# A change to a kernel

A Trainium2 kernel in raw Bass for eight cores. Each change is traced through the code before it is run; then its result is given, and at the end why.

## The inputs

From the reference program:

~~~python
D_MODEL = 1024
BATCH = 8
SEQ = 2048
DEPTH = 2
N_MIXERS = 2
GMLP_CHUNK = 128
GMLP_WIDTH = 2 * D_MODEL
GMLP_GROUPS = 8
GMLP_GROUP_DIM = GMLP_WIDTH // GMLP_GROUPS
N_HEADS = 8
HEAD_DIM = D_MODEL // N_HEADS
MOBA_BLOCK = 256
MOBA_TOPK = 3
MOBA_QCHUNK = 16
ROPE_THETA = 10000.0
D_FF = 2816
CONV_WIDTH = 3
EPS = 1e-6
NEG_INF = -1e30
N_A_LAYERS = (DEPTH + 1) // 2
N_B_LAYERS = DEPTH // 2
def setup_inputs(seed: int = 0) -> dict:
    key = jax.random.key(seed)
    ks = jax.random.split(key, 16)
    f32 = jnp.float32
    nrm = lambda k, shape, s: jax.random.normal(k, shape, f32) * s
    return {
        "x": nrm(ks[0], (BATCH, SEQ, D_MODEL), 1.0),
        "mix_norm": 1.0 + nrm(ks[1], (DEPTH, D_MODEL), 0.05),
        "a_w_in": nrm(ks[2], (N_A_LAYERS, D_MODEL, 2 * GMLP_WIDTH), D_MODEL ** -0.5),
        "a_v_gain": 1.0 + nrm(ks[3], (N_A_LAYERS, GMLP_WIDTH), 0.05),
        "a_w_s": nrm(ks[4], (N_A_LAYERS, GMLP_GROUPS, GMLP_CHUNK, GMLP_CHUNK), GMLP_CHUNK ** -0.5),
        "a_b_s": 1.0 + nrm(ks[5], (N_A_LAYERS, GMLP_GROUPS, GMLP_CHUNK), 0.1),
        "a_w_out": nrm(ks[6], (N_A_LAYERS, GMLP_WIDTH, D_MODEL), GMLP_WIDTH ** -0.5),
        "b_w_qkv": nrm(ks[7], (N_B_LAYERS, D_MODEL, 3 * D_MODEL), D_MODEL ** -0.5),
        "b_w_o": nrm(ks[8], (N_B_LAYERS, D_MODEL, D_MODEL), D_MODEL ** -0.5),
        "ffn_norm": 1.0 + nrm(ks[9], (DEPTH, D_MODEL), 0.05),
        "ffn_w_up": nrm(ks[10], (DEPTH, D_MODEL, 2 * D_FF), D_MODEL ** -0.5),
        "ffn_conv_w": nrm(ks[11], (DEPTH, CONV_WIDTH, 2 * D_FF), CONV_WIDTH ** -0.5),
        "ffn_conv_b": nrm(ks[12], (DEPTH, 2 * D_FF), 0.02),
        "ffn_w_down": nrm(ks[13], (DEPTH, D_FF, D_MODEL), D_FF ** -0.5),
        "final_norm": 1.0 + nrm(ks[14], (D_MODEL,), 0.05),
    }
~~~

## The kernel

This version passes the check below. Parts that the changes do not touch are left out, as marked.

~~~python
import numpy as np
import concourse.bass as bass
import concourse.mybir as mybir
from concourse.bass_utils import run_bass_kernel_spmd
F32 = mybir.dt.float32
BF16 = mybir.dt.bfloat16
I32 = mybir.dt.int32
AF = mybir.ActivationFunctionType
ALU = mybir.AluOpType
AX = mybir.AxisListType
D = 1024
SEQ = 2048
# ... lines 13 to 16 left out
BIG = 3.0e38
SLOTS = 4
# ... lines 19 to 55 left out
class Signal:
    def __init__(self, nc, name, steps, by=1):
        self.sem = nc.alloc_semaphore(name)
        self.at = {step: by * (n + 1) for n, step in enumerate(steps)}
        self.last = by * len(self.at)
NORMS = (0, 2, 1, 3, 4)
HALVES = range(2)
# ... lines 63 to 74 stand in the diff
SQ_SLOT = {k: n % 4 for n, k in enumerate(k for k in SQ if k[0] != 3)}
SQ_BEFORE = {k: m for m, k in zip([k for k in SQ if k[0] != 3], [k for k in SQ if k[0] != 3][4:])}
for _tt in TILES:
    for _c in CHUNKS:
# ... lines 79 to 81 left out
NT = [(g, tt) for g in NORMS for tt in TILES]
# ... lines 83 to 90 left out
STEPS = [(t, n) for t in TILES for n in range(2 * t + 2)]
NS = len(STEPS)
# ... lines 93 to 100 stand in the diff
ROPES = sorted(ROPE, key=ROPE.get)
def first_col(t, n):
# ... lines 103 to 107 left out
def chunks_in(h, i):
    if h == 7:
        return []
    first = i + sum(STEPS[k][1] == 0 for k in range(i))
    return [first, first + 1] if STEPS[i][1] == 0 else [first]
# ... lines 113 to 115 left out
def extras_in(h, i):
# ... lines 117 to 122 left out
        x.append(("out", h, 0))
    if i == 8:
# ... lines 125 to 131 stand in the diff
    if h == 7 and i in OUT_IN_LAST:
        tt, a, b = OUT_IN_LAST[i]
        x += [("wo", 1, tt, dc) for dc in range(a, b)]
    if h == 7 and i in (9, 15):
        x.append(("stat", 0 if i == 9 else 1))
    return x
def extras_behind(h):
    if h % 4 != 3:
        return []
# ... lines 141 to 158 stand in the diff
def bank_done_before(h, i):
    t, n = STEPS[i]
# ... lines 161 to 170 left out
def slab_order():
    seq = []
    for half in HALVES:
# ... lines 174 to 181 left out
    for h in HEADS:
# ... lines 183 to 188 left out
def build_nc():
    nc = bass.Bass("TRN2", target_bir_lowering=False)
# ... lines 191 to 199 left out
    def alloc(name, shape, dt, at=None):
        n = 2 if dt == BF16 else 4
        for s_ in shape[1:]:
            n *= s_
        off = sb_off[0] if at is None else at
        off = (off + 63) // 64 * 64
        assert off + n <= SB_LIMIT, (name, off, n)
        t = nc.alloc_sbuf_tensor_at(name, list(shape), dt, offset=off)
        if at is None:
            sb_off[0] = off + n
        return t
    hT = alloc("hT", [128, 8, SEQ], F32)
    yT = alloc("yT", [128, 8, SEQ], BF16)
# ... lines 213 to 217 left out
    wsb_at = (sb_off[0] + 63) // 64 * 64
# ... lines 219 to 223 left out
    km32 = alloc("km32", [128, 8], F32)
    kmb = alloc("kmb", [128, 8], BF16)
# ... lines 226 to 258 left out
    qT, kT, vh = [], [], []
    set_at = sb_off[0]
    for s_ in range(2):
        qT.append(alloc("qT%d" % s_, [128, SEQ], BF16))
        kT.append(alloc("kT%d" % s_, [128, SEQ], BF16))
# ... lines 264 to 270 stand in the diff
    sb_off[0] = conv_at
    kf = alloc("kf", [128, 640], F32, at=conv_at)
    pT = [alloc("pT%d" % i, [128, 2, 512], BF16) for i in range(2)] + [pT2]
    r1 = alloc("r1", [128, 2, 512], F32)
# ... lines 275 to 278 left out
    mrep3.append(alloc("mrep3_1", [128, 3, 512], BF16))
    late = cst_at + 4 * C_WS
# ... lines 281 to 287 stand in the diff
    negb = alloc("negb", [128, 8, 8], F32, at=small_at + 512)
    elig = alloc("elig", [128, 8, 8], BF16, at=small_at + 768)
    nm = alloc("nm", [128, 8, 8], BF16, at=small_at + 896)
# ... lines 291 to 298 left out
    def sig(name, steps, by=1):
        return Signal(nc, name, steps, by)
    SLABS = slab_order()
    SLAB_AT = {key: i for i, key in enumerate(SLABS)}
# ... lines 303 to 313 left out
    iota_done = sig("iota_done", ["io_f", "pcol", "tpos", "cm", "blk"])
# ... lines 315 to 317 left out
    masks_set = sig("masks_set", ["cm", "elig", "negb", "ones_v0", "ones_v1"])
    table = sig("table", ["freq", "sin", "cos"])
    sq_act = sig("sq_act", [k for k in SQ if act_squares(*k)])
    sq_dve = sig("sq_dve", [k for k in SQ if not act_squares(*k)])
# ... lines 322 to 329 stand in the diff
    WO = [(half, dc, tt) for half in HALVES for dc, tt in WO_ORDER[half]]
    v_mm, v_gelu, v_sq = sig("v_mm", VB), sig("v_gelu", VB), sig("v_sq", VB)
    ssq_zero, ss_sum, rv_sqrt, rv_ok = (sig(n, HALVES) for n in ("ssq_zero", "ss_sum", "rv_sqrt", "rv_ok"))
    v_scaled = sig("v_scaled", [(half, ch) for half in HALVES for ch in CHUNKS])
# ... lines 334 to 337 left out
    DN_ORDER = [[(dc, tt) for dc in CHUNKS for tt in TILES], tile_by_tile(TILES)]
# ... lines 339 to 345 left out
    HU = [(h, u) for h in HEADS for u in units_of(h)]
    ST = [(h, i) for h in HEADS for i in range(NS)]
    OB = [(h, t, x) for h in HEADS for t in TILES for x in range(2)]
    OT = [(h, t) for h in HEADS for t in TILES]
    WB = [(hg, tt, dc) for hg in range(2) for tt in TILES for dc in CHUNKS]
    unit_mm = sig("unit_mm", HU)
# ... lines 352 to 359 stand in the diff
    p_own = sig("p_own", [(h, i) for h, i in ST if STEPS[i][1] >= 2 * STEPS[i][0]])
# ... lines 361 to 365 left out
    for half in HALVES:
# ... lines 367 to 378 left out
    for h in HEADS:
# ... lines 380 to 384 left out
    def wait_h(e, g, tt, c):
        if g == 0:
            e.wait_ge(x_in[tt, c // 4].sem, x_in[tt, c // 4].last)
# ... lines 388 to 393 left out
    def ts(tt):
        return slice(tt * 512, (tt + 1) * 512)
    def gain(g, c):
        return cst[:, C_GAIN + g * 8 + c:C_GAIN + g * 8 + c + 1]
# ... lines 398 to 403 left out
    def bank_of(*user):
        return a_bank[BANK[user]]
    scale = float(128 ** -0.5)
    def pe_sums(e, g, tt, cs):
        bank = bank_of("stat", tt)[:, :] if g == 3 else pb[STAT[g][tt % 2]]
        for c in cs:
            if c == 0 and g == 3:
                pe_take(e, "stat", tt)
            elif c == 0 and tt >= 2:
                e.wait_ge(rs_ln.sem, rs_ln.at[g, tt - 2])
            if act_squares(g, tt, c):
                e.wait_ge(sq_act.sem, sq_act.at[g, tt, c])
            else:
                e.wait_ge(sq_dve.sem, sq_dve.at[g, tt, c])
            if (g, tt, c) == (0, 0, 0):
                e.wait_ge(setup.sem, setup.at["ones"])
# ... lines 420 to 429 stand in the diff
            for kh in range(2):
# ... lines 431 to 434 left out
            for ch in CHUNKS:
                t0, i = half * 1024 + ch * 128, vb * 8 + ch
                if half == 0 and vb == 0 and ch % 4 == 0:
                    pe_sums(e, 0, ch // 4, CHUNKS)
                if half == 0 and vb in (2, 3) and ch == 0:
                    pe_sums(e, 0, vb, CHUNKS)
                if half == 1 and (vb, ch) == (0, 2):
                    pe_sums(e, 2, 0, (7,))
                    pe_sums(e, 2, 1, (7,))
# ... lines 444 to 447 left out
                for k in CHUNKS:
# ... lines 449 to 453 left out
                    mm = e.matmul(pb[i % 6], lhsT=yT[:, k, t0:t0 + 128], rhs=wv[k // 4][:, k % 4, :], start=k == 0, stop=k == 7)
                mm.then_inc(v_mm.sem, 1)
    def pe_gmlp_u(e, half, p):
        fc, tt = p // 2, p % 2
# ... lines 458 to 465 left out
        for k in CHUNKS:
            mm = e.matmul(pb[p % 4], lhsT=wu[:, k, :], rhs=yT[:, k, ts(half * 2 + tt)], start=k == 0, stop=k == 7)
        mm.then_inc(u_mm.sem, 1)
    def pe_gmlp_mix(e, half, q):
        fc, tt = q // 2, q % 2
# ... lines 471 to 483 left out
    def pe_gmlp_out(e, half):
        for m, (dc, tt) in enumerate(WO_ORDER[half]):
# ... lines 486 to 493 left out
            wo = wt[:, 0:2048].rearrange("p (k c) -> p k c", k=16)
# ... lines 495 to 498 left out
            for k in range(16):
                mm = e.matmul(pb[m % 6], lhsT=wo[:, k, :], rhs=uT[:, k, ts(tt)], start=k == 0, stop=k == 15)
            mm.then_inc(wo_mm.sem, 1)
            if half == 0 and dc >= 1:
                pe_sums(e, 2, tt, (dc - 1,))
            if half == 1 and dc >= 4:
                for back, c in SUMS_BEHIND[dc]:
                    if tt >= back:
                        pe_sums(e, 2, 2 + tt - back, (c,))
    def pe_gmlp(e):
        for half in HALVES:
# ... lines 510 to 515 left out
    def pe_ffn(e, l):
        g = 2 + l
        for G in range(2):
            for j in range(11):
# ... lines 520 to 522 left out
                for tt in TILES:
                    n = 4 * j + tt
                    for b, w in enumerate("gu"):
# ... lines 526 to 532 left out
                        for k in CHUNKS:
                            if G == 0 and j == 0 and b == 0:
                                pe_wait_y(e, g, tt, k)
# ... lines 536 to 542 stand in the diff
                    if tt == 0:
                        e.wait_ge(wx_landed[dc - 4].sem, wx_landed[dc - 4].at[l])
# ... lines 545 to 554 left out
                for k in range(11):
                    mm = e.matmul(pb[banks[m % len(banks)]], lhsT=wd[:, k, :], rhs=actT[:, k, ts(tt)], start=k == 0, stop=k == 10)
                mm.then_inc(dn_mm.sem, 1)
                if G == 1 and dc >= 4:
                    for back, c in SUMS_BEHIND[dc]:
                        if tt >= back:
                            pe_sums(e, 1 if l == 0 else 4, tt - back, (c,))
    def pe_take(e, *user):
        before = BEFORE[user]
        if before is None:
            last = DN_ORDER[1][28 + BANK[user]]
            e.wait_ge(dn_add.sem, dn_add.at[(0, 1, *last)])
            return
        what, at = before[0], before[1:]
        if what == "unit" and at[1] < 8:
            e.wait_ge(r1_ok.sem, r1_ok.at[at])
        elif what == "unit":
            e.wait_ge(vh_ok.sem, vh_ok.at[at])
        elif what == "gate":
            e.wait_ge(gate.sem, gate.at[at[0], "gm"])
        elif what == "flip":
            e.wait_ge(mrow_ok.sem, mrow_ok.at[at[0]])
        elif what == "out":
            e.wait_ge(at_ok.sem, at_ok.at[at])
        elif what == "stat":
            e.wait_ge(rs_ln.sem, rs_ln.at[3, at[0]])
# ... lines 581 to 593 stand in the diff
            pe_take(e, "unit", h, u)
        if kind == "v":
            wvh = slab("Wvh%d" % h)[0][:, 0:1024].rearrange("p (k c) -> p k c", k=8)
            for c4 in range(2 * half, 2 * half + 2):
                tch = tt * 4 + c4
                for k in CHUNKS:
                    mm = e.matmul(bank[:, c4 * 128:(c4 + 1) * 128], lhsT=yT[:, k, tch * 128:(tch + 1) * 128], rhs=wvh[:, k, :],
                                  start=k == 0, stop=k == 7)
        else:
            wqk = slab("Wqk%d" % h)[0][:, 0:2048].rearrange("p (k b c) -> p k b c", k=8, b=2)
            for k in range(4 * half, 4 * half + 4):
                if h == 0 and kind == "k":
                    pe_wait_y(e, 1, tt, k)
                mm = e.matmul(bank[:, :], lhsT=wqk[:, k, "qk".index(kind), :], rhs=yT[:, k, ts(tt)], start=k == 0, stop=k == 7)
        if half == 1:
            mm.then_inc(unit_mm.sem, 1)
    def pe_gate(e, h):
        pe_take(e, "gate", h)
        e.wait_ge(km_ok.sem, km_ok.at[h])
        for a in range(8):
            mm = e.matmul(bank_of("gate", h)[:, a * 8:(a + 1) * 8], lhsT=qT[h % 2][:, (8 + a) * 128:(9 + a) * 128], rhs=kmb[:, :],
                          start=True, stop=True)
        mm.then_inc(gate_mm.sem, 1)
    def pe_flip_mask(e, h):
        pe_take(e, "flip", h)
        e.wait_ge(gate.sem, gate.at[h, "nm"])
        rows = bank_of("flip", h)[0:8, :].bitcast(BF16)
        for a in range(8):
            mm = e.transpose(rows[:, a * 128:(a + 1) * 128], nm[:, a, :], ident[:, :])
        mm.then_inc(flip_mm.sem, 1)
# ... lines 624 to 630 left out
    def pe_wo(e, hg, tt, dc):
        wt, landed, value = slab("Wob%d_%d" % (hg, dc // 4))
        wo = wt[:, (dc % 4) * 512:(dc % 4 + 1) * 512].rearrange("p (k c) -> p k c", k=4)
# ... lines 634 to 637 left out
        pe_take(e, "wo", hg, tt, dc)
        for k in range(4):
            mm = e.matmul(bank_of("wo", hg, tt, dc)[:, :], lhsT=wo[:, k, :], rhs=attnT[:, k, ts(tt)], start=k == 0, stop=k == 3)
        mm.then_inc(wb_mm.sem, 1)
    def pe_extra(e, what, *at):
        if what == "gate":
            pe_gate(e, *at)
        elif what == "flip":
            pe_flip_mask(e, *at)
# ... lines 647 to 660 stand in the diff
            kt = 2 * n + j
            mm = e.matmul(pair[g % 2][:, j, c0:512], lhsT=kT[s][:, kt * 128:(kt + 1) * 128],
                          rhs=qT[s][:, t * 512 + c0:(t + 1) * 512], start=True, stop=True)
        mm.then_inc(score_mm.sem, 1)
    def pe_pv(e, h, i):
# ... lines 666 to 669 left out
        elif n >= 2 * t:
            e.wait_ge(p_own.sem, p_own.at[h, i])
# ... lines 672 to 675 left out
        for x in range(2):
# ... lines 677 to 679 left out
            for j in range(2):
                kt = 2 * n + j
                for qi in range(2):
                    ql = 2 * x + qi
                    if kt <= 4 * t + ql:
                        mm = e.matmul(o_bank[x][:, qi * O_STEP:qi * O_STEP + 129], lhsT=p[:, j, ql * 128:(ql + 1) * 128],
# ... lines 686 to 695 stand in the diff
            pe_score(e, 0, i)
        for h in HEADS:
            for i in range(NS):
# ... lines 699 to 701 left out
                for c in chunks_in(h, i):
                    pe_chunk(e, h + 1, c)
                for extra in extras_in(h, i):
# ... lines 705 to 711 stand in the diff
    def act_square(e, g, tt, c):
        wait_h(e, g, tt, c)
        square_slot_free(e, g, tt, c)
        e.activation(out=(sqb3 if g == 3 else sqb)[:, SQ_SLOT[g, tt, c], :], in_=hT[:, c, ts(tt)], func=AF.Square).then_inc(sq_act.sem, 1)
    def rs_of(g, tt):
        return (rs3 if g == 3 else rs)[:, tt % 2, :]
    def act_rsqrt(e, g, tt):
        e.wait_ge(stat_mm.sem, stat_mm.at[g, tt, 7])
        if (g, tt) == (0, 0):
            e.wait_ge(setup.sem, setup.at["eps"])
# ... lines 722 to 732 stand in the diff
        e.activation(out=rs_of(g, tt), in_=rs_of(g, tt), func=AF.Exp, scale=-0.5).then_inc(rs_ok.sem, 1)
    def act_gmlp(e):
        for c in (0, 2, 4, 6):
            act_square(e, 0, 0, c)
        act_rsqrt(e, 0, 0)
        for half in HALVES:
            e.wait_ge(ssq_zero.sem, ssq_zero.at[half])
            for vb in range(4):
                for ch in CHUNKS:
                    if half == 0 and (vb, ch) in ((0, 4), (2, 0), (3, 0)):
                        act_rsqrt(e, 0, max(1, vb))
                    if half == 1 and (vb, ch) == (0, 2):
                        act_rsqrt(e, 2, 0)
                        act_rsqrt(e, 2, 1)
                    e.wait_ge(v_mm.sem, v_mm.at[half, vb, ch])
                    if half == 1 and vb == 0 and ch in (0, 6):
                        e.wait_ge(tab_out[ch // 6].sem, tab_out[ch // 6].last)
# ... lines 750 to 752 left out
                    e.activation(out=junk[:, :], in_=v, func=AF.Square, accum_out=ssq[:, ch, vb:vb + 1]).then_inc(v_sq.sem, 1)
            e.wait_ge(ss_sum.sem, ss_sum.at[half])
            e.activation(out=rv[:, :], in_=ss[:, :], func=AF.Sqrt, scale=1.0 / 2048, bias=epst[:, :]).then_inc(rv_sqrt.sem, 1)
            for p in range(32):
                fc, tt = p // 2, p % 2
                e.wait_ge(u_mm.sem, u_mm.at[half, fc, tt])
                e.activation(out=uT[:, fc, ts(tt)], in_=pb[p % 4], func=AF.Gelu_apprx_tanh).then_inc(u_gelu.sem, 1)
            if half == 0:
                e.wait_ge(setup.sem, setup.at["sign"])
                e.activation(out=s_pcol[:, 2:3], in_=s_pcol[:, 2:3], func=AF.Exp, scale=-float(np.log(ROPE_THETA)) / 64.0).then_inc(table.sem, 1)
                for c in CHUNKS:
# ... lines 764 to 768 left out
            else:
                for c in CHUNKS:
                    act_square(e, 2, 2, c)
                act_rsqrt(e, 2, 2)
                for c in CHUNKS:
                    act_square(e, 2, 3, c)
                act_rsqrt(e, 2, 3)
# ... lines 776 to 778 left out
    def act_ffn(e, l):
        for G in range(2):
            for n in range(44):
                j, tt, i = n // 4, n % 4, (44 * G + n) % R
                jj, c0 = G * 11 + j, 2 + 512 * (n % 4)
                for b, w, a, t, chunk in ((0, "g", ag, tg, jj), (1, "u", au, tu, 22 + jj)):
# ... lines 785 to 790 left out
                    e.activation(out=a[:, c0:c0 + 512], in_=bank[:, :], func=AF.Copy).then_inc(evac.sem, 1)
# ... lines 792 to 795 left out
                    e.activation(out=t[:, i, :], in_=bank[:, :], func=AF.Identity, scale=cw(l, chunk, 2), bias=cb(l, chunk)).then_inc(evac.sem, 1)
# ... lines 797 to 799 left out
        for tt in TILES:
            for c in CHUNKS:
                act_square(e, 1 if l == 0 else 4, tt, c)
            act_rsqrt(e, 1 if l == 0 else 4, tt)
# ... lines 804 to 807 left out
    def act_unit(e, h, u):
        kind, tt = UNITS[u]
        if kind == "v":
# ... lines 811 to 816 stand in the diff
        if g == 0:
            e.wait_ge(masks_set.sem, masks_set.at["negb"])
        if g >= 3:
            e.wait_ge(pv_mm.sem, pv_mm.at[(g - 3) // NS, (g - 3) % NS])
        e.activation(out=pT[g % 3][:, :, c0:512], in_=pair[g % 2][:, :, c0:512], func=AF.Exp, scale=scale).then_inc(p_exp.sem, 1)
    def act_turned(e, h, t):
# ... lines 823 to 825 left out
        e.activation(out=attnT[:, h % 4, ts(t)], in_=bank_of("out", h, t)[:, :].bitcast(BF16)[:, 0:512], func=AF.Copy).then_inc(at_ok.sem, 1)
    def act_squares_of(e, extras):
        for extra in extras:
            if extra[0] == "wo" and extra[1] == 1 and act_squares(3, extra[2], extra[3]):
                act_square(e, 3, extra[2], extra[3])
    def act_attn(e):
        for u in units_of(0):
            act_unit(e, 0, u)
        for i in range(AHEAD):
            act_exp(e, 0, i)
        for h in HEADS:
            for i in range(NS):
                ahead = step_ahead(h, i, AHEAD)
                if ahead:
# ... lines 840 to 846 stand in the diff
                    if extra[0] == "out":
                        act_turned(e, *extra[1:])
                if h == 7 and i in (10, 16):
                    act_rsqrt(e, 3, 0 if i == 10 else 1)
            if h == 7:
                act_squares_of(e, extras_in(7, NS - 1))
# ... lines 853 to 861 stand in the diff
        e.tensor_single_scalar(out=ident[:, :], in_=io_f[:, 0:128], scalar=0.0, op=ALU.is_equal).then_inc(setup.sem, 1)
        e.memset(ones[:, :], 1.0).then_inc(setup.sem, 1)
        e.memset(epst[:, :], EPS).then_inc(setup.sem, 1)
        e.tensor_single_scalar(out=msk[:, :], in_=io_f[:, 0:128], scalar=0.0, op=ALU.is_ge).then_inc(setup.sem, 1)
        e.wait_ge(iota_done.sem, iota_done.at["pcol"])
        e.tensor_single_scalar(out=s_pcol[:, 1:2], in_=s_pcol[:, 0:1], scalar=64.0, op=ALU.is_ge).then_inc(setup.sem, 1)
        e.wait_ge(setup.sem, setup.at["half"])
        e.scalar_tensor_tensor(out=s_pcol[:, 2:3], in0=s_pcol[:, 1:2], scalar=-64.0, in1=s_pcol[:, 0:1], op0=ALU.mult,
                               op1=ALU.add).then_inc(setup.sem, 1)
        e.tensor_scalar(out=s_pcol[:, 3:4], in0=s_pcol[:, 1:2], scalar1=-2.0, scalar2=1.0, op0=ALU.mult, op1=ALU.add).then_inc(setup.sem, 1)
    def dve_mixing_weights(e):
        e.wait_ge(setup.sem, setup.at["msk"])
        e.wait_ge(cst_in[1].sem, cst_in[1].last)
        e.tensor_tensor(out=wsb[:, :, :], in0=cst[:, C_WS:C_WS + 1024].rearrange("p (g t) -> p g t", g=8),
                        in1=msk[:, :].unsqueeze(1).to_broadcast([128, 8, 128]), op=ALU.mult).then_inc(setup.sem, 1)
    def dve_angle(e, w, n):
# ... lines 878 to 880 left out
        if n == 0:
            if w == "sin":
                e.wait_ge(iota_done.sem, iota_done.at["tpos"])
                e.wait_ge(table.sem, table.at["freq"])
            e.tensor_scalar(out=dst[:, :], in0=s_kf[:, :], scalar1=s_pcol[:, 2:3], scalar2=0.0 if w == "sin" else float(np.pi / 2),
                            op0=ALU.mult, op1=ALU.add).then_inc(angle.sem, 1)
            return
        e.wait_ge(angle.sem, angle.at["cos", 0] if (w, n) == ("sin", 1) else angle.at["sin", 5] if n == 1 else angle.at[w, n - 1])
        if n == 1:
            e.tensor_scalar(out=s_ktmp[:, :], in0=dst[:, :], scalar1=float(1.0 / (2 * np.pi)), scalar2=None, op0=ALU.mult).then_inc(angle.sem, 1)
        elif n == 2:
            e.tensor_copy(out=s_kf[:, :], in_=s_ktmp[:, :]).then_inc(angle.sem, 1)
        elif n in (3, 4):
            e.scalar_tensor_tensor(out=dst[:, :], in0=s_kf[:, :], scalar=-c1 if n == 3 else -c2, in1=dst[:, :], op0=ALU.mult,
# ... lines 895 to 897 left out
    def dve_sign(e):
        e.wait_ge(table.sem, table.at["sin"])
        e.tensor_scalar(out=s_sin[:, :], in0=s_sin[:, :], scalar1=s_pcol[:, 3:4], scalar2=None, op0=ALU.mult).then_inc(angle.sem, 1)
    def dve_square(e, g, tt, c):
        if act_squares(g, tt, c):
            return
        wait_h(e, g, tt, c)
        square_slot_free(e, g, tt, c)
        e.tensor_tensor(out=(sqb3 if g == 3 else sqb)[:, SQ_SLOT[g, tt, c], :], in0=hT[:, c, ts(tt)], in1=hT[:, c, ts(tt)],
# ... lines 907 to 914 stand in the diff
            e.scalar_tensor_tensor(out=hT[:, c, ts(tt)] if g == 4 else yT[:, c, ts(tt)], in0=hT[:, c, ts(tt)], scalar=gain(g, c),
                                   in1=rs_of(g, tt), op0=ALU.mult, op1=ALU.mult).then_inc(y_dve.sem, 1)
    def dve_mixed(e, half, q):
        fc, tt = q // 2, q % 2
# ... lines 919 to 922 left out
        e.scalar_tensor_tensor(
# ... lines 924 to 926 left out
            in1=cst[:, C_BB + gr * 128:C_BB + (gr + 1) * 128].unsqueeze(1).to_broadcast([128, 4, 128]),
            op0=ALU.mult, op1=ALU.add).then_inc(t1_ok.sem, 1)
        e.wait_ge(t1_ok.sem, t1_ok.at[half, fc, tt])
        e.wait_ge(u_gelu.sem, u_gelu.at[half, fc, tt])
        e.tensor_tensor(out=uT[:, fc, ts(tt)], in0=t1[:, tt, :], in1=uT[:, fc, ts(tt)], op=ALU.mult).then_inc(us_ok.sem, 1)
    def dve_gmlp(e):
        e.memset(ssq[:, :, :], 0.0).then_inc(ssq_zero.sem, 1)
        for tt in TILES:
            for c in CHUNKS:
                dve_square(e, 0, tt, c)
            dve_y(e, 0, tt, CHUNKS)
            if tt == 2:
                dve_mixing_weights(e)
        for half in HALVES:
            if half == 1:
                e.wait_ge(ss_sum.sem, ss_sum.at[0])
                e.memset(ssq[:, :, :], 0.0).then_inc(ssq_zero.sem, 1)
                dve_y(e, 2, 0, CHUNKS)
                dve_y(e, 2, 1, CHUNKS)
            e.wait_ge(v_sq.sem, v_sq.at[half, 3, 7])
            e.reduce_sum(out=ss[:, :], in_=ssq[:, :, :], axis=AX.X).then_inc(ss_sum.sem, 1)
# ... lines 948 to 950 left out
            for ch in CHUNKS:
                e.tensor_scalar(out=vtm[:, ch, :], in0=vtm[:, ch, :], scalar1=rv[:, ch:ch + 1], scalar2=None, op0=ALU.mult).then_inc(v_scaled.sem, 1)
            for q in range(32):
                dve_mixed(e, half, q)
            for m, (dc, tt) in enumerate(WO_ORDER[half]):
                gs = ts(half * 2 + tt)
                e.wait_ge(wo_mm.sem, wo_mm.at[half, dc, tt])
                e.tensor_tensor(out=hT[:, dc, gs], in0=pb[m % 6], in1=hT[:, dc, gs], op=ALU.add).then_inc(wo_add.sem, 1)
# ... lines 959 to 962 left out
                if half == 1 and tt == 1 and dc >= 5:
                    dve_y(e, 2, 2, {5: (0, 1, 2), 6: (3, 4, 5), 7: (6, 7)}[dc])
    def dve_ffn(e, l):
        dve_y(e, 2 + l, 3, CHUNKS)
# ... lines 967 to 969 left out
        for G in range(2):
            for n in range(44):
                i, c0, jj = (44 * G + n) % R, 2 + 512 * (n % 4), G * 11 + n // 4
                for k in (1, 0):
                    for w, a, t, chunk in (("g", ag, tg, jj), ("u", au, tu, 22 + jj)):
# ... lines 975 to 979 left out
                        e.scalar_tensor_tensor(out=t[:, i, :], in0=a[:, lo:lo + 512], scalar=cw(l, chunk, k), in1=t[:, i, :],
                                               op0=ALU.mult, op1=ALU.add).then_inc(tap.sem, 1)
# ... lines 982 to 985 left out
            for m, (dc, tt) in enumerate(DN_ORDER[G]):
                e.wait_ge(dn_mm.sem, dn_mm.at[l, G, dc, tt])
                e.tensor_tensor(out=hT[:, dc, ts(tt)], in0=pb[banks[m % len(banks)]], in1=hT[:, dc, ts(tt)], op=ALU.add).then_inc(dn_add.sem, 1)
                if G == 1 and dc == 4 and tt >= 2:
                    dve_y(e, 1 if l == 0 else 4, tt - 2, (6, 7))
                if G == 1 and dc >= 5 and tt >= 1:
                    dve_y(e, 1 if l == 0 else 4, tt - 1, {5: (0, 1), 6: (2, 3), 7: (4, 5)}[dc])
        dve_y(e, 1 if l == 0 else 4, 2, (6, 7))
        if l == 1:
            dve_y(e, 4, 3, CHUNKS)
    def dve_gate(e, l, G, n):
        i = (44 * G + n) % R
        e.wait_ge(gate_gelu.sem, gate_gelu.at[l, G, n])
        e.wait_ge(tap.sem, tap.at[l, G, n, "u0"])
# ... lines 1000 to 1006 stand in the diff
        e.wait_ge(masks_set.sem, masks_set.at["elig"])
        e.tensor_scalar(out=negb[:, :, :], in0=elig[:, :, :], scalar1=-1.0, scalar2=1e30, op0=ALU.add, op1=ALU.mult).then_inc(masks_set.sem, 1)
        for s in range(2):
            e.memset(vh[s][:, :, 128:130], 1.0).then_inc(masks_set.sem, 1)
    def dve_rope(e, h, u):
        k, cols = ROPE[h, u], ts(UNITS[u][1])
        e.wait_ge(unit_mm.sem, unit_mm.at[h, u])
        if k == 0:
            e.wait_ge(cos_in.sem, cos_in.last)
            e.wait_ge(sin_in.sem, sin_in.last)
        if k >= 2:
            e.wait_ge(rope_ok.sem, rope_ok.at[ROPES[k - 2]])
        e.tensor_tensor(out=r2[0:64, k % 2, :], in0=bank_of("unit", h, u)[64:128, :], in1=sinT[64:128, cols], op=ALU.mult).then_inc(r2_ok.sem, 1)
        e.tensor_tensor(out=r2[64:128, k % 2, :], in0=bank_of("unit", h, u)[0:64, :], in1=sinT[0:64, cols], op=ALU.mult).then_inc(r2_ok.sem, 1)
        e.tensor_tensor(out=r1[:, k % 2, :], in0=bank_of("unit", h, u)[:, :], in1=cosT[:, cols], op=ALU.mult).then_inc(r1_ok.sem, 1)
# ... lines 1022 to 1032 stand in the diff
            e.wait_ge(masks_set.sem, masks_set.at["negb"])
# ... lines 1034 to 1048 stand in the diff
            e.wait_ge(mask_out.sem, mask_out.at[h - 1])
        e.tensor_copy(out=mrow[:, :], in_=bank_of("flip", h)[0:8, :].bitcast(BF16)).then_inc(mrow_ok.sem, 1)
    def dve_masks(e, h, i):
# ... lines 1052 to 1060 stand in the diff
                mask_in = mask_in2 if t == 2 else mask_in3
                e.wait_ge(mask_in.sem, mask_in.at[h])
# ... lines 1063 to 1067 left out
            e.tensor_tensor(out=p[:, :, a:b], in0=p[:, :, a:b], in1=rows.unsqueeze(1).to_broadcast([128, 2, b - a]),
                            op=ALU.min).then_inc(p_sel.sem, 1)
    def dve_normalize(e, h, t, x):
        last = STEPS.index((t, 2 * t + x))
        e.wait_ge(pv_mm.sem, pv_mm.at[h, last])
# ... lines 1073 to 1080 left out
        e.tensor_tensor(out=an[:, t % 2, x, :, :], in0=tiles[:, :, 0:128], in1=rec[:, x, :].unsqueeze(2).to_broadcast([128, 2, 128]),
                        op=ALU.mult).then_inc(an_ok.sem, 1)
    def dve_wo(e, hg, tt, dc):
# ... lines 1084 to 1086 left out
        e.tensor_tensor(out=hT[:, dc, ts(tt)], in0=bank_of("wo", hg, tt, dc)[:, :], in1=hT[:, dc, ts(tt)], op=ALU.add).then_inc(wb_add.sem, 1)
    def dve_extra(e, what, *at):
        if what == "gate":
            dve_gates(e, *at)
        elif what == "flip":
# ... lines 1092 to 1099 stand in the diff
            if n == 0:
                dve_y(e, 1, 3, CHUNKS)
# ... lines 1102 to 1104 left out
        for h in HEADS:
            for i in range(NS):
                done = bank_done_before(h, i)
                if done and not (h == 4 and i == 0):
                    dve_normalize(e, *done)
                after = step_ahead(h, i, 1)
                if after:
# ... lines 1112 to 1128 stand in the diff
            while issued[0] < min(SLAB_AT[key] + 1 + ahead, len(SLABS)):
                i = issued[0]
                name = SLABS[i][0]
                o, ne = offs[name]
                if i >= SLOTS:
                    done, step = slab_done[SLABS[i - SLOTS]]
                    e.wait_ge(done.sem, done.at[step])
                e.dma_start(out=wslots[i % SLOTS][:, 0:ne], in_=wts_d[:, o:o + ne]).then_inc(w_landed[i % SLOTS].sem, 16)
                issued[0] += 1
        def load_rest(name, turn, slots, first):
# ... lines 1139 to 1152 stand in the diff
        load_through(("Wv0_1", 0), 0)
        e.wait_ge(x_in[1, 0].sem, x_in[1, 0].last)
# ... lines 1155 to 1157 left out
        e.iota(s_kf[:, :], pattern=[[1, SEQ]], base=0, channel_multiplier=0, allow_small_or_imprecise_dtypes=True).then_inc(iota_done.sem, 1)
# ... lines 1159 to 1162 left out
        load_through(("Wd0_1_0", 0))
        e.wait_ge(tap.sem, tap.at[0, 1, 43, "u0"])
# ... lines 1165 to 1172 stand in the diff
            load_through(("Wqk%d" % h, 0))
            for u in ropes_of(h):
                kind, tt = UNITS[u]
                k = ROPE[h, u]
                e.wait_ge(r1_ok.sem, r1_ok.at[h, u])
                e.wait_ge(r2_ok.sem, r2_ok.at[h, u])
                e.tensor_tensor(out=(qT if kind == "q" else kT)[h % 2][:, ts(tt)], in0=r1[:, k % 2, :], in1=r2[:, k % 2, :],
# ... lines 1180 to 1186 stand in the diff
        load_rest("Wd1_1_%d", 1, wxd, 4)
    def sp_program(e):
        def load_x(tt, hf):
            e.dma_start(out=hT[:, 4 * hf:4 * hf + 4, ts(tt)], in_=xT_d[4 * hf:4 * hf + 4, :, ts(tt)].rearrange("c p t -> p c t")
# ... lines 1191 to 1211 left out
        for t_ in tab_out:
            e.wait_ge(t_.sem, t_.last)
# ... lines 1214 to 1216 left out
        for h in HEADS:
            e.wait_ge(mrow_ok.sem, mrow_ok.at[h])
            e.dma_start(out=mask_d[h], in_=mrow[:, :]).then_inc(mask_out.sem, 16)
            e.wait_ge(mask_out.sem, mask_out.at[h])
            if h > 0:
                e.wait_ge(p_sel.sem, p_sel.at[h - 1, STEPS.index((2, 4))])
            e.dma_start(out=mrep2[:, :, :], in_=mask_d[h][0:4, 0:512].partition_broadcast(128)).then_inc(mask_in2.sem, 16)
            e.dma_start(out=mrep2d[:, :], in_=mask_d[h][4, 256:512].partition_broadcast(128)).then_inc(mask_in2.sem, 16)
            if h > 0:
                e.wait_ge(p_sel.sem, p_sel.at[h - 1, STEPS.index((3, 6))])
# ... lines 1227 to 1230 left out
        for tt in range(3):
            e.wait_ge(y_dve.sem, y_dve.at[4, tt, 7])
            e.dma_start(out=out_d[:, :, ts(tt)].rearrange("c p t -> p c t"), in_=hT[:, :, ts(tt)]).then_inc(out_done.sem, 16)
        for c in (0, 2, 4, 6):
            e.wait_ge(y_dve.sem, y_dve.at[4, 3, c + 1])
            e.dma_start(out=out_d[c:c + 2, :, ts(3)].rearrange("c p t -> p c t"), in_=hT[:, c:c + 2, ts(3)]).then_inc(out_done.sem, 16)
        e.wait_ge(out_done.sem, out_done.last)
    with nc.Block() as block:
        @block.tensor
        def _(e):
# ... lines 1241 to 1244 left out
            pe_sums(e, 4, 3, (6, 7))
# ... lines 1246 to 1337 left out
    return np.stack(outs, axis=0).astype(np.float32)
~~~

## The check

Each version is built for the chip and then run in the instruction-level simulator with its race detector on. The run must end, and the outputs must be finite and agree with the reference within bounds. A version can fail by a data race, a semaphore race, a deadlock, NaN or inf, wrong values, a read of memory that it has not written, or a refusal by the build. The simulator fills memory that was never written with NaN and refuses most reads of bytes that still belong to an earlier tile.

## Change 1, to the kernel above

~~~diff
--- before.py
+++ after.py
@@ -63,12 +63,8 @@
 TILES = range(4)
 CHUNKS = range(8)
 HEADS = range(8)
-def pool_makes(g, tt, c):
-    return (g, tt) == (3, 0)
 def act_squares(g, tt, c):
-    if g == 0:
-        return tt == 0 and c % 2 == 0
-    return g != 3 or c % 2 == 0
+    return g != 0 or tt == 0 and c % 2 == 0
 SQ = [(0, tt, c) for tt in TILES for c in CHUNKS]
 SQ += [(2, tt, c) for c in CHUNKS for tt in range(2)] + [(2, tt, c) for tt in (2, 3) for c in CHUNKS]
 SQ += [(g, tt, c) for g in (1, 3, 4) for tt in TILES for c in CHUNKS]
@@ -93,8 +89,9 @@
 UNITS = [("k", 0), ("k", 1), ("k", 2), ("k", 3), ("q", 2), ("q", 3), ("q", 0), ("q", 1), ("v", 0), ("v", 1), ("v", 2), ("v", 3)]
 AHEAD = 2
 FIRST_UNITS = (0, 1, 2, 8, 9, 10, 4, 3, 5, 6, 7, 11)
+OTHER_UNITS = (0, 1, 8, 2, 3, 9, 4, 5, 10, 6, 7, 11)
 def units_of(h):
-    return FIRST_UNITS if h == 0 else tuple(range(12))
+    return FIRST_UNITS if h == 0 else OTHER_UNITS
 def ropes_of(h):
     return [u for u in units_of(h) if u < 8]
 ROPE = {(h, u): 8 * h + n for h in range(8) for n, u in enumerate(ropes_of(h))}
@@ -125,7 +122,7 @@
         x.append(("out", h, 1))
     if i == (13 if h == 7 else 15):
         x.append(("out", h, 2))
-    if h < 7 and i == 13:
+    if h < 7 and i == 14:
         x.append(("gate", h + 1))
     if h < 7 and i == 17:
         x.append(("flip", h + 1))
@@ -141,18 +138,18 @@
     if h == 3:
         return [("wo", 0, tt, dc) for tt in range(3) for dc in range(8)] + [("out", 3, 3)] + [("wo", 0, 3, dc) for dc in range(8)]
     last = [("wo", 1, 3, dc) for dc in range(8)]
-    return [("out", 7, 3)] + last[:2] + [("stat", 2)] + last[2:] + [("stat", 3)]
+    return [("out", 7, 3)] + last + [("stat", 2), ("stat", 3)]
 def bank_users():
     order = [("unit", 0, u) for u in units_of(0)] + [("gate", 0)]
     for h in range(8):
         for i in range(NS):
-            order += [("unit", h + 1, c // 2) for c in chunks_in(h, i) if c % 2 == 0]
+            order += [("unit", h + 1, units_of(h + 1)[c // 2]) for c in chunks_in(h, i) if c % 2 == 0]
             order += extras_in(h, i)
         order += extras_behind(h)
     bank, before, last = {}, {}, {}
     b = 1
     for user in order:
-        b = user[2] % 2 if user[0] == "unit" and user[1] else 1 - b
+        b = OTHER_UNITS.index(user[2]) % 2 if user[0] == "unit" and user[1] else 1 - b
         bank[user], before[user], last[b] = b, last.get(b), user
     return bank, before
 BANK, BEFORE = bank_users()
@@ -264,7 +261,8 @@
         vh.append(alloc("vh%d" % s_, [128, 16, 130], BF16))
     sqb3 = alloc("sqb3", [128, 8, 512], BF16, at=set_at)
     rs3 = alloc("rs3", [128, 2, 512], F32, at=set_at + 8192)
-    cmpt = alloc("cmpt", [128, 8, 8, 8], BF16)
+    top = alloc("top", [128, 8, 8], F32)
+    junk_k = alloc("junk_k", [128, 2, 256], BF16)
     mrep2d = alloc("mrep2d", [128, 256], BF16)
     pT2 = alloc("pT2", [128, 2, 512], BF16)
     assert sb_off[0] <= conv_at
@@ -281,7 +279,7 @@
     r2 = alloc("r2", [128, 2, 512], F32, at=late)
     an = alloc("an", [128, 2, 2, 2, 128], BF16, at=late + 4096)
     mrow = alloc("mrow", [8, 1024], BF16, at=late + 6144)
-    cm = alloc("cm", [128, 2, 256], BF16, at=wsb_at)
+    cm = alloc("cm", [128, 128], BF16, at=wsb_at)
     mrep3d = alloc("mrep3d", [128, 256], BF16, at=wsb_at + 1024)
     gm = alloc("gm", [128, 8, 8], F32, at=small_at)
     rank = alloc("rank", [128, 8, 8], F32, at=small_at + 256)
@@ -322,8 +320,7 @@
     stat_mm = sig("stat_mm", SQ)
     rs_ln = sig("rs_ln", NT)
     rs_ok = sig("rs_ok", NT)
-    y_dve = sig("y_dve", [(g, tt, c) for g, tt in NT for c in CHUNKS if not pool_makes(g, tt, c)])
-    y_half, y_pool = (sig(n, [(g, tt, c) for g, tt in NT for c in CHUNKS if pool_makes(g, tt, c)]) for n in ("y_half", "y_pool"))
+    y_dve = sig("y_dve", [(g, tt, c) for g, tt in NT for c in CHUNKS])
     VB = [(half, vb, ch) for half in HALVES for vb in range(4) for ch in CHUNKS]
     UT = [(half, fc, tt) for half in HALVES for fc in range(16) for tt in range(2)]
     WO_ORDER = [[(dc, tt) for dc in CHUNKS for tt in range(2)], tile_by_tile(range(2))]
@@ -352,8 +349,10 @@
     r1_ok, rope_ok = sig("r1_ok", ROPES), sig("rope_ok", ROPES)
     r2_ok = sig("r2_ok", ROPES, 2)
     vh_ok = sig("vh_ok", [(h, u) for h in HEADS for u in range(8, 12)])
-    km_sum, km_ok, gate_mm, flip_mm, mrow_ok = (sig(n, HEADS) for n in ("km_sum", "km_ok", "gate_mm", "flip_mm", "mrow_ok"))
-    gate = sig("gate", [(h, w) for h in HEADS for w in ("gm", "cmp", "rank", "sel", "nm")])
+    km_zero, km_ok, gate_mm, flip_mm, mrow_ok = (sig(n, HEADS) for n in ("km_zero", "km_ok", "gate_mm", "flip_mm", "mrow_ok"))
+    km_sum = sig("km_sum", [(h, n) for h in HEADS for n in range(8)])
+    gate = sig("gate", [(h, w) for h in HEADS for w in ("gm", "top", "nm")])
+    gate_top = sig("gate_top", [(h, a) for h in HEADS for a in range(8)])
     mask_out = sig("mask_out", HEADS, 16)
     mask_in2, mask_in3 = sig("mask_in2", HEADS, 32), sig("mask_in3", HEADS, 48)
     score_mm, p_exp, pv_mm = sig("score_mm", ST), sig("p_exp", ST), sig("pv_mm", ST)
@@ -420,10 +419,7 @@
             e.matmul(bank, lhsT=ones[:, :], rhs=(sqb3 if g == 3 else sqb)[:, SQ_SLOT[g, tt, c], :], start=c == 0,
                      stop=c == 7).then_inc(stat_mm.sem, 1)
     def pe_wait_y(e, g, tt, c):
-        if pool_makes(g, tt, c):
-            e.wait_ge(y_pool.sem, y_pool.at[g, tt, c])
-        else:
-            e.wait_ge(y_dve.sem, y_dve.at[g, tt, c])
+        e.wait_ge(y_dve.sem, y_dve.at[g, tt, c])
     def pe_gmlp_v(e, half):
         for vb in range(4):
             wv = []
@@ -536,7 +532,7 @@
                             mm = e.matmul(pb[bank], lhsT=wu[:, k, b, :], rhs=yT[:, k, ts(tt)], start=k == 0, stop=k == 7)
                         mm.then_inc(up_mm.sem, 1)
                         if G == 0 and n == 0 and b == 0:
-                            pe_sums(e, g, 3, (6, 7))
+                            pe_sums(e, g, 3, (6, 7) if l == 0 else CHUNKS)
             for m, (dc, tt) in enumerate(DN_ORDER[G]):
                 if G == 1 and dc >= 4:
                     wt = wxd[dc - 4]
@@ -581,13 +577,13 @@
         else:
             e.wait_ge(wb_add.sem, wb_add.at[at])
     def pe_chunk(e, h, c):
-        u, half = c // 2, c % 2
+        u, half = units_of(h)[c // 2], c % 2
         kind, tt = UNITS[u]
         bank = bank_of("unit", h, u)
         if c == 0:
             wt, landed, value = slab("Wqk%d" % h)
             e.wait_ge(landed, value)
-        if c == 16:
+        if (u, half) == (8, 0):
             wt, landed, value = slab("Wvh%d" % h)
             e.wait_ge(landed, value)
         if half == 0:
@@ -647,14 +643,14 @@
         elif what == "out":
             pe_turn_out(e, *at)
         elif what == "stat":
-            pe_sums(e, 3, at[0], range(6) if at[0] == 3 else CHUNKS)
+            pe_sums(e, 3, at[0], CHUNKS)
         else:
             pe_wo(e, *at)
     def pe_score(e, h, i):
         t, n = STEPS[i]
         c0, s, g = first_col(t, n), h % 2, h * NS + i
-        if i == 0:
-            e.wait_ge(rope_ok.sem, rope_ok.at[h, 7])
+        if n == 0 and t < 2:
+            e.wait_ge(rope_ok.sem, rope_ok.at[h, UNITS.index(("q", t))])
         if g >= 2:
             e.wait_ge(p_exp.sem, p_exp.at[(g - 2) // NS, (g - 2) % NS])
         for j in range(2):
@@ -686,10 +682,9 @@
                                       rhs=vh[s][:, kt, 0:129], start=kt == 0 and qi == 0, stop=kt == 4 * t + ql, skip_group_check=True)
         mm.then_inc(pv_mm.sem, 1)
     def pe_attn(e):
-        for n, u in enumerate(units_of(0)):
-            pe_chunk(e, 0, 2 * u)
-            pe_chunk(e, 0, 2 * u + 1)
-            if n == 0:
+        for c in range(24):
+            pe_chunk(e, 0, c)
+            if c == 1:
                 pe_sums(e, 1, 3, (6, 7))
         pe_gate(e, 0)
         for i in range(AHEAD):
@@ -705,7 +700,8 @@
                     pe_extra(e, *extra)
                 pe_pv(e, h, i)
             for extra in extras_behind(h):
-                pe_extra(e, *extra)
+                if extra != ("stat", 3):
+                    pe_extra(e, *extra)
     def square_slot_free(e, g, tt, c):
         if (g, tt, c) in SQ_BEFORE:
             e.wait_ge(stat_mm.sem, stat_mm.at[SQ_BEFORE[g, tt, c]])
@@ -722,11 +718,7 @@
         if tt >= 2 or g in (2, 1, 4):
             main = [k for k in NT if k[0] != 3]
             done = (g, tt - 2) if g == 3 else main[main.index((g, tt)) - 2]
-            for c in (6, 7):
-                if pool_makes(*done, c):
-                    e.wait_ge(y_pool.sem, y_pool.at[(*done, c)])
-                else:
-                    e.wait_ge(y_dve.sem, y_dve.at[(*done, c)])
+            e.wait_ge(y_dve.sem, y_dve.at[(*done, 7)])
         bank = bank_of("stat", tt)[:, :] if g == 3 else pb[STAT[g][tt % 2]]
         e.activation(out=rs_of(g, tt), in_=bank, func=AF.Ln, scale=1.0 / D, bias=epst[:, :]).then_inc(rs_ln.sem, 1)
         e.wait_ge(rs_ln.sem, rs_ln.at[g, tt])
@@ -811,6 +803,19 @@
             e.wait_ge(unit_mm.sem, unit_mm.at[h, u])
             e.activation(out=vh[h % 2][:, tt * 4:(tt + 1) * 4, 0:128], in_=bank_of("unit", h, u)[:, :].rearrange("p (a c) -> p a c", a=4),
                          func=AF.Copy).then_inc(vh_ok.sem, 1)
+        if u == 5:
+            act_key_means(e, h)
+    def act_key_means(e, h):
+        e.wait_ge(rope_ok.sem, rope_ok.at[h, 3])
+        e.wait_ge(km_zero.sem, km_zero.at[h])
+        if h > 0:
+            e.wait_ge(gate_mm.sem, gate_mm.at[h - 1])
+        for n in range(8):
+            e.activation(out=junk_k[:, n % 2, :], in_=kT[h % 2][:, n * 256:(n + 1) * 256], func=AF.Copy, accum_out=km32[:, n:n + 1]).then_inc(km_sum.sem, 1)
+            if n >= 1:
+                e.wait_ge(km_sum.sem, km_sum.at[h, n - 1])
+        e.wait_ge(km_sum.sem, km_sum.at[h, 7])
+        e.activation(out=kmb[:, :], in_=km32[:, :], func=AF.Copy, scale=1.0 / 256).then_inc(km_ok.sem, 1)
     def act_exp(e, h, i):
         c0, g = first_col(*STEPS[i]), h * NS + i
         e.wait_ge(score_mm.sem, score_mm.at[h, i])
@@ -840,7 +845,7 @@
                     act_exp(e, *ahead)
                 for c in chunks_in(h, i):
                     if c % 2 == 1:
-                        act_unit(e, h + 1, c // 2)
+                        act_unit(e, h + 1, units_of(h + 1)[c // 2])
                 if h == 7 and i > 0:
                     act_squares_of(e, extras_in(7, i - 1))
                 for extra in extras_in(h, i):
@@ -853,9 +858,8 @@
             for extra in extras_behind(h):
                 if extra[0] == "out":
                     act_turned(e, *extra[1:])
-                if extra == ("wo", 1, 3, 3):
-                    act_rsqrt(e, 3, 2)
                 act_squares_of(e, [extra])
+        act_rsqrt(e, 3, 2)
         act_rsqrt(e, 3, 3)
     def dve_setup(e):
         e.wait_ge(iota_done.sem, iota_done.at["io_f"])
@@ -907,8 +911,6 @@
                         op=ALU.mult).then_inc(sq_dve.sem, 1)
     def dve_y(e, g, tt, cs):
         for c in cs:
-            if pool_makes(g, tt, c):
-                continue
             e.wait_ge(rs_ok.sem, rs_ok.at[g, tt])
             if (g, tt, c) == (0, 0, 0):
                 e.wait_ge(cst_in[0].sem, cst_in[0].last)
@@ -1000,7 +1002,7 @@
         e.tensor_tensor(out=actT[:, n // 4, ts(n % 4)], in0=tg[:, i, :], in1=tu[:, i, :], op=ALU.mult).then_inc(act_ok.sem, 1)
     def dve_attn_consts(e):
         e.wait_ge(iota_done.sem, iota_done.at["blk"])
-        e.tensor_scalar(out=cm[:, :, :], in0=kf[:, 0:512].rearrange("p (j i) -> p j i", j=2), scalar1=0.0, scalar2=BIG,
+        e.tensor_scalar(out=cm[:, :], in0=kf[:, 0:128], scalar1=0.0, scalar2=BIG,
                         op0=ALU.is_ge, op1=ALU.mult).then_inc(masks_set.sem, 1)
         e.tensor_single_scalar(out=elig[:, :, :], in_=kf[:, 512:576].rearrange("p (a b) -> p a b", a=8), scalar=0.0,
                                op=ALU.is_ge).then_inc(masks_set.sem, 1)
@@ -1022,11 +1024,10 @@
     def dve_unit(e, h, u):
         if u < 8:
             dve_rope(e, h, u)
-        if u == 5:
-            e.wait_ge(rope_ok.sem, rope_ok.at[h, 3])
-            e.reduce_sum(out=km32[:, :], in_=kT[h % 2][:, :].rearrange("p (n t) -> p n t", n=8), axis=AX.X).then_inc(km_sum.sem, 1)
-            e.wait_ge(km_sum.sem, km_sum.at[h])
-            e.tensor_scalar(out=kmb[:, :], in0=km32[:, :], scalar1=1.0 / 256, scalar2=None, op0=ALU.mult).then_inc(km_ok.sem, 1)
+        if u == 4:
+            if h > 0:
+                e.wait_ge(km_ok.sem, km_ok.at[h - 1])
+            e.memset(km32[:, :], 0.0).then_inc(km_zero.sem, 1)
     def dve_gates(e, h):
         e.wait_ge(gate_mm.sem, gate_mm.at[h])
         if h == 0:
@@ -1034,15 +1035,13 @@
         e.tensor_tensor(out=gm[:, :, :], in0=bank_of("gate", h)[:, 0:64].rearrange("p (a b) -> p a b", a=8), in1=negb[:, :, :],
                         op=ALU.add).then_inc(gate.sem, 1)
         e.wait_ge(gate.sem, gate.at[h, "gm"])
-        e.tensor_tensor(out=cmpt[:, :, :, :], in0=gm[:, :, :].unsqueeze(2).to_broadcast([128, 8, 8, 8]),
-                        in1=gm[:, :, :].unsqueeze(3).to_broadcast([128, 8, 8, 8]), op=ALU.is_gt).then_inc(gate.sem, 1)
-        e.wait_ge(gate.sem, gate.at[h, "cmp"])
-        e.reduce_sum(out=rank[:, :, :], in_=cmpt[:, :, :, :], axis=AX.X).then_inc(gate.sem, 1)
-        e.wait_ge(gate.sem, gate.at[h, "rank"])
-        e.scalar_tensor_tensor(out=rank[:, :, :], in0=rank[:, :, :], scalar=3.0, in1=elig[:, :, :], op0=ALU.is_lt,
+        for a in range(8):
+            e.max(out=top[:, a, :], in_=gm[:, a, :]).then_inc(gate_top.sem, 1)
+        e.wait_ge(gate_top.sem, gate_top.at[h, 7])
+        e.tensor_tensor(out=rank[:, :, :], in0=gm[:, :, :], in1=top[:, :, 2:3].to_broadcast([128, 8, 8]), op=ALU.is_ge).then_inc(gate.sem, 1)
+        e.wait_ge(gate.sem, gate.at[h, "top"])
+        e.scalar_tensor_tensor(out=nm[:, :, :], in0=rank[:, :, :], scalar=BIG, in1=elig[:, :, :], op0=ALU.mult,
                                op1=ALU.mult).then_inc(gate.sem, 1)
-        e.wait_ge(gate.sem, gate.at[h, "sel"])
-        e.tensor_scalar(out=nm[:, :, :], in0=rank[:, :, :], scalar1=BIG, scalar2=None, op0=ALU.mult).then_inc(gate.sem, 1)
     def dve_mask_rows(e, h):
         e.wait_ge(flip_mm.sem, flip_mm.at[h])
         if h > 0:
@@ -1052,9 +1051,9 @@
         t, n = STEPS[i]
         p = pT[(h * NS + i) % 3]
         if n >= 2 * t:
-            own = slice((n - 2 * t) * 256, (n - 2 * t) * 256 + 256)
+            own = bass.AP(tensor=p, offset=(n - 2 * t) * 256, ap=[[1024, 128], [512 + 128, 2], [1, 128]])
             e.wait_ge(p_exp.sem, p_exp.at[h, i])
-            e.tensor_tensor(out=p[:, :, own], in0=p[:, :, own], in1=cm[:, :, :], op=ALU.min).then_inc(p_own.sem, 1)
+            e.tensor_tensor(out=own, in0=own, in1=cm[:, :].unsqueeze(1).to_broadcast([128, 2, 128]), op=ALU.min).then_inc(p_own.sem, 1)
         if masked_cols(t, n):
             a, b = masked_cols(t, n)
             if n == 0:
@@ -1092,8 +1091,6 @@
             dve_mask_rows(e, *at)
         elif what == "wo":
             dve_wo(e, *at)
-            if at[0] == 1:
-                dve_square(e, 3, at[1], at[2])
     def dve_attn(e):
         for n, u in enumerate(units_of(0)):
             dve_unit(e, 0, u)
@@ -1112,17 +1109,19 @@
                     dve_masks(e, *after)
                 for c in chunks_in(h, i):
                     if c % 2 == 1:
-                        dve_unit(e, h + 1, c // 2)
+                        dve_unit(e, h + 1, units_of(h + 1)[c // 2])
                 for extra in extras_in(h, i):
                     dve_extra(e, *extra)
-                if h == 7 and i in (17, 18, 19):
-                    dve_y(e, 3, 1, {17: (0, 1, 2), 18: (3, 4, 5), 19: (6, 7)}[i])
+                if h == 7 and 12 <= i:
+                    dve_y(e, 3, 0, (i - 12,))
             if h % 4 == 3:
                 dve_normalize(e, h, 3, 1)
             for extra in extras_behind(h):
                 dve_extra(e, *extra)
-                if extra == ("wo", 1, 3, 5):
-                    dve_y(e, 3, 2, CHUNKS)
+                if h == 7 and extra[0] in ("out", "wo") and extra[-1] < 7:
+                    dve_y(e, 3, 1, (0, 1) if extra[0] == "out" else () if extra[-1] == 6 else (extra[-1] + 2,))
+            if h == 7:
+                dve_y(e, 3, 2, CHUNKS)
     def pool_program(e):
         issued = [0]
         def load_through(key, ahead=SLOTS - 1):
@@ -1139,14 +1138,6 @@
             for i in range(4):
                 o, ne = offs[name % (4 + i)]
                 e.dma_start(out=slots[i][:, 0:ne], in_=wts_d[:, o:o + ne]).then_inc(wx_landed[i].sem, 16)
-        def pool_y(g, tt):
-            for c in CHUNKS:
-                e.wait_ge(rs_ok.sem, rs_ok.at[g, tt])
-                if c >= 2:
-                    e.wait_ge(y_pool.sem, y_pool.at[g, tt, c - 2])
-                e.tensor_tensor(out=r1[:, c % 2, :], in0=hT[:, c, ts(tt)], in1=rs_of(g, tt), op=ALU.mult).then_inc(y_half.sem, 1)
-                e.wait_ge(y_half.sem, y_half.at[g, tt, c])
-                e.tensor_scalar(out=yT[:, c, ts(tt)], in0=r1[:, c % 2, :], scalar1=gain(g, c), scalar2=None, op0=ALU.mult).then_inc(y_pool.sem, 1)
         e.iota(io_f[:, :], pattern=[[1, 256]], base=0, channel_multiplier=-1, allow_small_or_imprecise_dtypes=True).then_inc(iota_done.sem, 1)
         e.iota(s_pcol[:, 0:1], pattern=[[0, 1]], base=0, channel_multiplier=1, allow_small_or_imprecise_dtypes=True).then_inc(iota_done.sem, 1)
         e.wait_ge(x_in[0, 0].sem, x_in[0, 0].last)
@@ -1165,8 +1156,7 @@
         load_rest("Wd0_1_%d", 0, wxd, 4)
         load_through(("Wqk0", 0))
         e.wait_ge(dn_mm.sem, dn_mm.at[0, 1, 7, 3])
-        e.iota(kf[:, 0:512].rearrange("p (j i) -> p j i", j=2), pattern=[[-128, 2], [1, 256]], base=0, channel_multiplier=-1,
-               allow_small_or_imprecise_dtypes=True).then_inc(iota_done.sem, 1)
+        e.iota(kf[:, 0:128], pattern=[[1, 128]], base=0, channel_multiplier=-1, allow_small_or_imprecise_dtypes=True).then_inc(iota_done.sem, 1)
         e.iota(kf[:, 512:576].rearrange("p (a b) -> p a b", a=8), pattern=[[1, 8], [-2, 8]], base=6, channel_multiplier=0,
                allow_small_or_imprecise_dtypes=True).then_inc(iota_done.sem, 1)
         for h in HEADS:
@@ -1180,7 +1170,6 @@
                                 op=ALU.add).then_inc(rope_ok.sem, 1)
             load_through(("Wvh%d" % h, 0))
         load_through(("Wob1_0", 0))
-        pool_y(3, 0)
         load_through(("Wup1_0", 0))
         load_through(("Wd1_1_0", 0))
         e.wait_ge(tap.sem, tap.at[1, 1, 43, "u0"])
~~~

### Trace

1. Hunks in order.
   - `pool_makes` goes. `act_squares` gives ScalarE every square of g = 3.
   - `OTHER_UNITS` reorders units for h ≥ 1. The gate moves from i = 13 to 14. `extras_behind(7)` is reordered. `bank_users` takes its parity from `OTHER_UNITS`.
   - `cmpt` (1024 B) becomes `top` (256 B) plus `junk_k` (1024 B). `cm` shrinks to [128,128].
   - `y_half` and `y_pool` go. `km_zero` and `gate_top` are new, `km_sum` gets 8 steps a head, `gate` gets 3.
   - PE: the sums of (3,3) move into the FFN, `pe_chunk` maps through `units_of`, and the score wait is split by t.
   - ScalarE: `act_key_means` writes km32, junk_k and kmb. `act_rsqrt(3, 2)` moves later.
   - VectorE: km32 memset, `e.max` gating, the diagonal `own` pattern, more `dve_y` calls.
   - Pool: `pool_y` goes and the iota is smaller.

2. Does the hand-built `own` pattern hit the right bytes? p is [128, 2, 512], so a row is 1024 elements. For n = 2t the offset is 0: j = 0 covers columns 0–127 and j = 1 covers element 640, its columns 128–255. For n = 2t+1 the offset is 256: columns 256–383 and 384–511. These are the diagonal tiles kt = 4t+ql. The unmasked half of j = 1 (ql one lower) is never read, because of `if kt <= 4t + ql`. The partition step is one row in dim 0, and the later steps stay inside the row (256+640+128 = 1024), as the Trainium skill's SBUF page asks. `cm` holds BIG where i − p ≥ 0, so keys on partitions keep the causal side. Closed.

3. Does `e.max` keep the selection? elig is 6 + a − 2b ≥ 0, so a = 0 gives b = 0..3: at least four eligible blocks. The third of eight sorted maxima is therefore an eligible value, and `is_ge` against `top[:, :, 2:3]` selects the same set as "fewer than 3 greater", ties included. `nm` = rank·BIG·elig. Waits: the compare follows `gate_top.at[h, 7]`, nm follows `gate.at[h, "top"]`, and the next head's "gm" value (3(h+1)+1) requires the previous nm. Closed.

4. Key means. `km32` is zeroed at u = 4, after `km_ok.at[h - 1]`. ScalarE waits for `km_zero.at[h]` and `rope_ok.at[h, 3]`. Unit 4 precedes unit 5 in both orders. For OTHER_UNITS the rope order is 0,1,2,3,4,5,6,7, so that value covers all four k ropes. For FIRST_UNITS it is 0,1,2,4,3,5,6,7, which also covers them. junk_k: activation n+1 reuses the slot of n−1 after `km_sum.at[h, n - 1]`. kmb is overwritten after `gate_mm.at[h - 1]`. Closed for km32 and kmb.

5. Who orders qT before the gate matmul? `pe_gate` reads `qT[h % 2][:, (8 + a) * 128:(9 + a) * 128]`, columns 1024–2047, which are units 4 (q,2) and 5 (q,3). Those bytes are written by Pool's rope add, which increments `rope_ok`. `pe_gate` has two waits: `pe_take(e, "gate", h)` and `km_ok.at[h]`. It has no `rope_ok` wait of its own.
   - Through km_ok: ScalarE waited only for `rope_ok.at[h, 3]`, the fourth rope of a head h ≥ 1. Units 4 and 5 are the fifth and sixth. Not covered.
   - Through the bank: this depends on the schedule, run next.

6. `chunks_in` by hand, with n = 0 at i = 0, 2, 6, 12: i=0 [0,1], i=1 [2], i=2 [3,4], …, i=10 [13], i=11 [14], i=12 [15,16], i=13 [17], i=14 [18], i=15 [19], …, i=19 [23]. Position 6 (unit 4) ends at i = 10, position 7 (unit 5) at i = 12, position 8 (unit 10) at i = 13. Position 9 (unit 6) starts at i = 14 and ends at i = 15.
   At i = 14 unit 6 takes bank 1, so a gate directly after it takes `1 - b` = bank 0. The printed last user there is unit 10, begun at i = 12. `pe_take` then waits for `vh_ok` of unit 10: a ScalarE copy, which follows `act_key_means` but no rope 4 or 5.
   Unit 6's own `pe_take` on bank 1 falls behind unit 5 and waits for `r1_ok` of unit 5. That says VectorE finished r1. VectorE's own wait there is `rope_ok.at[ROPES[k - 2]]`, unit 3. Pool's add consumes r1 afterwards, so r1_ok is before, not after, the qT write.

7. Could another chain reach PE? VectorE first waits for rope 4 in `dve_rope` of unit 6, at its iteration 15, and for rope 5 in unit 7, at iteration 17. PE's gate at i = 14 precedes both. PE's pv(13) needs masks issued at VectorE's iteration 12 before its unit work. Scores at i = 14 belong to step 16 of head h, whose ropes are older. Slabs: `load_through(("Wqk%d" % h, 0))` runs ahead and issues before that head's ropes, and Wvh is needed already at position 2. Some of `extras_in` is left out, but an "out" user gives only `at_ok`, from ScalarE, which carries no rope 4 or 5 wait on printed lines.

8. Was this ordered before? The old order put units 6 and 7 at positions 6 and 7, both done by i = 12. At i = 13 the gate sat on bank 1, behind unit 7, whose `r1_ok` follows VectorE's wait for rope 5. That accidental chain ordered qT. For head 0 now: position 10 of FIRST_UNITS is unit 7 on bank 0, the gate's bank, and its rope index 7 waits for rope index 5 = unit 5. Head 0 stays ordered. Heads 1–7 lose the chain.

9. Is the lost order harmless because engines run in program order? Pool and PE are separate engines, and the Trainium skill's overview says they synchronise only through semaphores. Two steps of slack usually let the add finish, but no semaphore says so. The fault stands as an unordered write and read of SBUF.

10. Remaining places. Scores: t < 2 waits for q units 6 and 7; t = 2, 3 use units 4 and 5, earlier in `rope_ok`. Wvh is waited for at (8, 0), the first v unit in each order. The stat change: ScalarE squares of (3,3) may wait for stat 2, which PE reaches after all "wo" units, and those need only `wb_add` from VectorE; no cycle shows. `dve_y(e, 3, 0, …)` at i ≥ 12 follows the rsqrt at i = 10. The set region grows by 256 B; its limit `conv_at` cannot be formed from printed lines.

11. Ranking: the only fault found is the gate matmul of heads 1–7 reading qT columns 1024–2047 without being ordered after Pool's rope adds of units 4 and 5. It is absent from happens-before on every schedule in the printed lines, and is first met in head 0's step 14 with gate(1). The forecast is a data race.

Verdict before the run: it fails with a data race (chance of passing: 9 in 100).

### Result

The version failed with a data race.

~~~text
RaceCondition: Single-core race (core 0)
READ(qT1_92) without proper synchronization with prior op WRITE(qT1_92) which is Pool instruction #130, but this READ is only synchronized with Pool instructions through #129.
Prior Instruction I-20049 :  PL TensorTensor out=[dt.bfloat16@qT1_92_set+1024:[[2048, 128], [1, 512]]] in=[dt.float32@r1_104_set:[[1024, 128], [1, 512]], dt.float32@r2_108_set:[[1024, 128], [1, 512]]] op=AluOpType.add  update:S[rope_ok]++1
Current Instruction I-5437 :  PE Matmult out=[dt.float32@pb6_set:[[512, 128], [1, 8]]] in=[dt.bfloat16@kmb_56_set:[[8, 128], [1, 8]], dt.bfloat16@qT1_92_set+1024:[[2048, 128], [1, 128]]] start_tensor_calc=True stop_tensor_calc=True tile_size=(128, 128) tile_position=(0, 0) 
~~~

## Trying a fix

Steps 5 to 8 found it. The write at qT1_92+1024 is Pool's rope add of unit 4; the read is the a = 0 matmul of gate(1), ordered only through Pool instruction #129, not #130. `pe_gate` must wait for `rope_ok.at[h, 5]`, which covers units 4 and 5 in both orders.

~~~diff
--- before.py
+++ after.py
@@ -606,4 +606,5 @@
     def pe_gate(e, h):
         pe_take(e, "gate", h)
+        e.wait_ge(rope_ok.sem, rope_ok.at[h, 5])
         e.wait_ge(km_ok.sem, km_ok.at[h])
         for a in range(8):
~~~

Unit 5 is the sixth rope of a head in both orders, so its count includes unit 4. PE has issued unit 5 by step 12, and VectorE's and Pool's work for it needs nothing behind the gate at step 14, so no cycle appears. No bytes or counts change. The remaining risk is a second fault behind the first, chiefly bank or slot reuse in left-out lines around the moved sums of (3,3). Chance of passing: 85 in 100.

The patched version passed the check.

The run confirms that ordering the gate behind rope 5 removes the reported race and hides no second fault in the simulator; the patched version was not run on a chip. It is a cure: the gate matmuls now start only after Pool's adds of units 4 and 5 have completed. The same count in `act_key_means` would also give the order, since `pe_gate` waits for `km_ok`. The try's "gate(1)" is likely: the message names no head.

## Why change 1 failed

The deciding rule, from the Trainium skill's overview, is that engines run in parallel and synchronise only through semaphores. Before the change the order reached `qT` by accident: on the printed lines the gate took unit 7's bank, and `r1_ok` of unit 7 followed VectorE's `rope_ok` wait for unit 5. A chip could therefore read stale `qT`; slack may often hide it (not run).

The trace in hindsight. Steps 5 and 6 decided it, and step 8 correctly named the old protection. A clause of step 10 is false: it says the last "wo" units need only `wb_add` from VectorE, but `("wo", 1, 3, 1)` takes the bank of `("out", 7, 3)`, so `pe_take` waits for `at_ok` from ScalarE. The conclusion stands, since ScalarE runs `act_turned` for that tile before the last squares of (3,3). Steps 6 and 7 rest partly on left-out `extras_in` lines, and say so by "directly after" and "printed lines"; the message agrees. The patched version keeps the code behind step 10's open doubts, so its run settles the space limit and the feared stat cycle for build and simulator.

To carry over. When units are reordered or a consumer moves to another step, list every buffer the consumer reads and find a semaphore wait reaching each writer, since a bank's reuse may have been the only one.
